# A change to a kernel

A Trainium2 kernel in raw Bass. Each change is traced through the code before it is run; then its result is given, and at the end why.

## The inputs

From the reference program:

~~~python
D_MODEL = 1024
BATCH = 1
SEQ = 256
DEPTH = 2
DEC_BATCH = 1
DEC_SEQ = 64
PAST_LEN = 512
CHUNK = 64
POOL_WINDOWS = (2, 4, 8, 16)
N_POOL_GROUPS = len(POOL_WINDOWS)
POOL_GW = D_MODEL // N_POOL_GROUPS
POOL_BUF = max(POOL_WINDOWS) - 1
WINDOW = 128
N_BACK = WINDOW // CHUNK
HEAD_DIM = 64
N_HEADS = D_MODEL // HEAD_DIM
N_KV_HEADS = 4
GROUP = N_HEADS // N_KV_HEADS
D_FF = 7 * D_MODEL // 2
N_EXPERTS = 8
TOP_K = 2
PLE_DIM = 256
EPS = 1e-6
N_A = DEPTH // 2
N_B = DEPTH - N_A
N_DENSE = (DEPTH + 1) // 2
N_MOE = DEPTH // 2
NEG = -1e30
kernel_name = 'yoco_pool_swa_sink_stream_step'
_drawn_inputs = setup_inputs
def setup_inputs(seed: int = 0) -> dict:
    key = jax.random.key(seed)
    ks = iter(jax.random.split(key, 40))
    f32 = jnp.float32
    def nrm(shape, scale=1.0):
        return jax.random.normal(next(ks), shape, f32) * scale
    kv_buf = _kv_buf_len()
    kvw = N_KV_HEADS * HEAD_DIM
    qw = N_HEADS * HEAD_DIM
    return {
        'x_prompt': nrm((BATCH, SEQ, D_MODEL)),
        'x_sample': nrm((DEC_BATCH, DEC_SEQ, D_MODEL)),
        'state_pool': nrm((N_A, DEC_BATCH, POOL_BUF, D_MODEL)),
        'cache_k': nrm((DEC_BATCH, kv_buf, N_KV_HEADS, HEAD_DIM)),
        'cache_v': nrm((DEC_BATCH, kv_buf, N_KV_HEADS, HEAD_DIM)),
        'p_prompt': nrm((DEPTH, BATCH, SEQ, PLE_DIM)),
        'p_sample': nrm((DEPTH, DEC_BATCH, DEC_SEQ, PLE_DIM)),
        'g_mix': 1.0 + nrm((DEPTH, D_MODEL), 0.05),
        'g_ffn': 1.0 + nrm((DEPTH, D_MODEL), 0.05),
        'g_ple': 1.0 + nrm((DEPTH, D_MODEL), 0.05),
        'g_kv': 1.0 + nrm((D_MODEL,), 0.05),
        'g_final': 1.0 + nrm((D_MODEL,), 0.05),
        'w_pool': nrm((N_A, N_POOL_GROUPS, POOL_GW, POOL_GW), POOL_GW ** -0.5),
        'pool_scale': 1.0 + nrm((N_A, D_MODEL), 0.1),
        'w_q': nrm((N_B, D_MODEL, qw), D_MODEL ** -0.5),
        'b_q': nrm((N_B, qw), 0.02),
        'w_k': nrm((D_MODEL, kvw), D_MODEL ** -0.5),
        'b_k': nrm((kvw,), 0.02),
        'w_v': nrm((D_MODEL, kvw), D_MODEL ** -0.5),
        'b_v': nrm((kvw,), 0.02),
        'w_o': nrm((N_B, qw, D_MODEL), qw ** -0.5),
        'sinks': nrm((N_B, N_HEADS), 0.5),
        'w1_dense': nrm((N_DENSE, D_MODEL, D_FF), D_MODEL ** -0.5),
        'w3_dense': nrm((N_DENSE, D_MODEL, D_FF), D_MODEL ** -0.5),
        'w2_dense': nrm((N_DENSE, D_FF, D_MODEL), D_FF ** -0.5),
        'w_router': nrm((N_MOE, D_MODEL, N_EXPERTS), D_MODEL ** -0.5),
        'b_router': nrm((N_MOE, N_EXPERTS), 0.01),
        'w1_moe': nrm((N_MOE, N_EXPERTS, D_MODEL, D_FF), D_MODEL ** -0.5),
        'w3_moe': nrm((N_MOE, N_EXPERTS, D_MODEL, D_FF), D_MODEL ** -0.5),
        'w2_moe': nrm((N_MOE, N_EXPERTS, D_FF, D_MODEL), D_FF ** -0.5),
        'w_ple_proj': nrm((DEPTH, PLE_DIM, D_MODEL), PLE_DIM ** -0.5),
        'w_ple_gate': nrm((DEPTH, D_MODEL, D_MODEL), D_MODEL ** -0.5),
    }
def setup_inputs(seed=0):
    import zlib
    import numpy as np
    out = dict(_drawn_inputs(seed))
    spreads = {}
    factors = {'g_ple': 2.957, 'b_q': 8.0, 'b_k': 3.053, 'sinks': 34.518, 'b_router': 4.858, 'b_v': 2.674}
    for name, (base, spread) in spreads.items():
        noise = np.random.default_rng([zlib.crc32(name.encode()), seed]).standard_normal(out[name].shape)
        drawn = base * np.exp(spread * noise) if base else spread * noise
        out[name] = __import__('jax').numpy.asarray(drawn.astype(out[name].dtype))
    for name, factor in factors.items():
        out[name] = (out[name] * factor).astype(out[name].dtype)
    return out
~~~

## The kernel

This version passes the check below. Parts that the changes do not touch are left out, as marked.

~~~python
import concourse.bass as bass
from concourse import mybir
from contextlib import ExitStack
F32 = mybir.dt.float32
F32R = mybir.dt.float32r
BF16 = mybir.dt.bfloat16
I32 = mybir.dt.int32
U32 = mybir.dt.uint32
ALU = mybir.AluOpType
ACT = mybir.ActivationFunctionType
AX = mybir.AxisListType
P = 128
D, TP, TS = 1024, 256, 64
T = TP + TS
KC = D // P
FF = 3584
FC = FF // P
NE = 8
# ... lines 19 to 24 left out
G_MIX0, G_FFN0, G_PLE0, G_KV, G_MIX1, G_FFN1, G_PLE1, G_FIN, POOL_SC, B_Q, B_K, B_V = range(12)
NVEC = 12
UNIT, NRAW, NSPL = 2048, 6, 3
Q_POOL = 0
Q_UP = 1
NUP = FF // 256
Q_DOWN = Q_UP + 2 * NUP
# ... lines 32 to 34 left out
Q_Q = Q_V + 1
Q_O = Q_Q + 4
Q_EMB = Q_O + 4
Q_MOE = Q_EMB + 1
# ... lines 39 to 44 left out
POS = {s: 2 * n for n, s in enumerate(SEQ)}
# ... lines 46 to 56 left out
RND = NU // NRAW
def build(nc, A):
    ctx = ExitStack()
    with ctx:
        def sb(name, shape, dt=F32):
            return ctx.enter_context(nc.sbuf_tensor("s_" + name, shape, dt))
        def sem(name):
            return ctx.enter_context(nc.semaphore(name))
        PS = ctx.enter_context(nc.psum_tensor("PS", [P, 8, 512], F32))
# ... lines 66 to 81 left out
        tri = sb("tri", [P, P])
        iota_i = sb("iota_i", [P, 16], I32)
        inv = sb("inv", [P, 16])
        iota = sb("iota", [P, T])
        wr = sb("wr", [P, KC, LGROUP])
        fold = sb("fold", [P, NE])
        br = sb("br", [P, NE])
# ... lines 89 to 95 stand in the diff
        top = sb("top", [P, 3, NE])
        topi = sb("topi", [P, 3, NE], U32)
# ... lines 98 to 104 stand in the diff
        rrest = sb("rrest", [P, 3])
        gpart = sb("gpart", [P, 3, NE, 3], BF16)
        grest = sb("grest", [P, 3, NE])
        Pm = sb("Pm", [P, 3, P], BF16)
        PT = sb("PT", [P, T], F32R)
        sn, gs = sb("sn", [P, 3]), sb("gs", [P, 2])
        ix, ixn, ixs = sb("ix", [P, 1], U32), sb("ixn", [P, 1], U32), sb("ixs", [P, 1], U32)
# ... lines 112 to 114 left out
        cnt = sb("cnt", [1, 4])
# ... lines 116 to 120 left out
        Ah3, Al3 = view(Ah, 0, KC * T, KC), view(Al, 0, KC * T, KC)
# ... lines 122 to 125 left out
        tail, head = view(G, 7 * D + 8 * BAND, 4 * TS, 4), view(G, 7 * D + 8 * BAND + 4 * TS, 16)
# ... lines 127 to 137 left out
        NKEY = TP + 128 + TS
# ... lines 139 to 162 left out
        hi_ready, lo_ready, unit_done = sem("hi_ready"), sem("lo_ready"), sem("unit_done")
        slots_freed = sem("slots_freed")
        yhalf_done = sem("yhalf_done")
        half_done, part_done, kv_left = sem("half_done"), sem("part_done"), sem("kv_left")
        consts, chain = sem("consts"), sem("chain")
# ... lines 168 to 175 left out
        score_done, max_ready, exp_done, p_ready = sem("score_done"), sem("max_ready"), sem("exp_done"), sem("p_ready")
        pT_done, pT_ready, pv_done, oh_ready, ol_ready = sem("pT_done"), sem("pT_ready"), sem("pv_done"), sem("oh_ready"), sem("ol_ready")
        fold_ready, part_logits, part_moved = sem("fold_ready"), sem("part_logits"), sem("part_moved")
        lg_done, top_ready, gexp_ready, sel_ready, pos_done, routed = (sem(n) for n in (
# ... lines 180 to 187 left out
        y_ready, y_summed, y_back, yT_done, y_added, stepped = (sem(n) for n in (
# ... lines 189 to 195 left out
        def _(sp):
# ... lines 197 to 249 left out
            for half in range(2):
                for t in range(3):
                    r, o = TS if t == 2 else P, 512 * half
# ... lines 253 to 257 left out
            with sp.Fori(0, m * NE + (NE - 1)) as i:
                for n in range(NRAW, NU):
                    expert(i % NE, n, i * RND)
                for n in range(NRAW):
                    load(Q_MOE + NU + n, A["w_moe"][bass.ds(((i + 1) % NE) * NU + n, 1)].rearrange("a p n -> p (a n)"), i * RND)
            last = m * (NE * RND) + (NE - 1) * RND
            for n in range(NRAW, NU):
                expert(NE - 1, n, last)
                if n == NBACK - 4:
                    sp.wait_ge(y_summed, m * (16 * NE) + (64 + 16 * (NE - 1)))
                    for t in range(3):
                        r = TS if t == 2 else P
                        sp.dma_start(yback[0:r, t, :], y_dram[P * t:P * t + r, :]).then_inc(y_back, 16)
            for n in range(4):
                load(Q_MOE + NU + n, A["w_trunk"][Q_MOE + n], last)
            for t in range(3):
                r = TS if t == 2 else P
                sp.wait_ge(yfirst_ready, t + 1)
                sp.wait_ge(ysecond_ready, t + 1)
                sp.dma_start(A["y"][P * t:P * t + r, :], yrows[0:r, t, :]).then_inc(y_stored, 16)
# ... lines 278 to 284 stand in the diff
            pool.memset(eps[:, :], EPS).then_inc(consts, 1)
            pool.iota(iota_i[:, :], pattern=[[1, 16]], base=1, channel_multiplier=0).then_inc(consts, 1)
            pool.dma_start(hrows[TS:TS + HIST, 2, :], A["hist"]).then_inc(hist_loaded, 16)
            steps = [0]
            def step(ins):
                steps[0] += 1
                ins.then_inc(built, 1)
                pool.wait_ge(built, steps[0])
            pool.wait_ge(consts, 3)
            pool.affine_select(out=ident[:, :], in_=ones[:, :], compare_op=ALU.is_equal, fill=0.0, base=0,
                               pattern=[[-1, P]], channel_multiplier=1).then_inc(consts, 1)
# ... lines 296 to 307 left out
            pool.iota(iota[:, :], pattern=[[1, T]], base=0, channel_multiplier=0,
                      allow_small_or_imprecise_dtypes=True).then_inc(consts, 1)
            pool.iota(slot[:, :], pattern=[[0, 1]], base=0, channel_multiplier=1,
                      allow_small_or_imprecise_dtypes=True).then_inc(consts, 1)
            pool.iota(tg[:, :, 0], pattern=[[0, 3]], base=0, channel_multiplier=1,
                      allow_small_or_imprecise_dtypes=True).then_inc(consts, 1)
            pool.iota(tg[:, :, 1], pattern=[[P, 3]], base=-T, channel_multiplier=0,
                      allow_small_or_imprecise_dtypes=True).then_inc(consts, 1)
# ... lines 316 to 328 stand in the diff
            pool.dma_start(A["pool_sample"], hrows[TS - HIST:TS, 2, :]).then_inc(pool_stored, 16)
            pool.wait_ge(unit_done, Q_PROJ + 1)
            pool.memset(xrow, 0.0).then_inc(consts, 1)
            pool.wait_ge(consts, NCONST + 2)
            for t in range(4):
                r = TS if t == 2 else P
                a = P * t - (P - TS if t == 3 else 0)
                pool.dma_start(y_dram[a:a + r, :], xrow[0:r, :]).then_inc(y_summed, 16)
            def gather_rows(count):
                pool.wait_ge(ix_ready, count)
                pool.sem_inc(fetch_begun, 1)
                pool.indirect_dma_start(xrow, None, rows_dram, bass.IndirectOffsetOnAxis(ix[:, 0:1], 0)).then_inc(xrow_loaded, 16)
# ... lines 341 to 352 left out
            pool.tensor_copy(gpart[:, :, :, 0], gate[:, :, :]).then_inc(gpart_ready, 1)
            pool.wait_ge(gpart_ready, 1)
            pool.tensor_tensor(grest[:, :, :], gate[:, :, :], gpart[:, :, :, 0], ALU.subtract).then_inc(gpart_ready, 1)
# ... lines 356 to 361 left out
            with pool.Fori(0, m * NE + (NE - 1)) as i:
# ... lines 363 to 367 left out
                pool.indirect_dma_start(y_dram, bass.IndirectOffsetOnAxis(ixs[:, 0:1], 0), yrow, None,
                                        compute_op=ALU.add).then_inc(y_summed, 16)
        @block.scalar
        def _(act):
# ... lines 372 to 375 left out
            def hi(q, r=0):
                act.wait_ge(raw_loaded[q % NRAW], r * 16 + 16 * (q // NRAW + 1))
                if q >= NSPL:
                    act.wait_ge(unit_done, r * NRAW + (q - NSPL + 1))
                for o in (0, UNIT // 2):
                    nc.scalar.activation(Sh[:, q % NSPL, o:o + UNIT // 2], raw[:, q % NRAW, o:o + UNIT // 2], ACT.Copy).then_inc(hi_ready, 1)
# ... lines 382 to 392 left out
            def root_columns(k):
                act.wait_ge(stat_done, k + 1)
                nc.scalar.activation(stdc[:, 0:2], PS[:, STATB[k], 0:2], ACT.Sqrt, bias=eps[:, :], scale=1.0 / D)
                nc.scalar.activation(stdc[0:TS, 2:3], PS[0:TS, STATB[k], 2:3], ACT.Sqrt, bias=eps[0:TS, :], scale=1.0 / D).then_inc(std_ready, 1)
# ... lines 397 to 401 left out
            def high_g(s, g, k, c0=0, c1=KC):
                for c in range(c0, c1):
                    act.wait_ge(x_ready, KC * (k - 1) + (c | (k == 1)) + 1)
                    nc.scalar.activation(operand(Ah, s, c), xT[:, c, :], ACT.Copy, scale=vec[:, g, c:c + 1]).then_inc(hh_ready, 1)
            act.wait_ge(consts, 2)
            table(ACT.Sqrt)
            for t in range(3):
                r = TS if t == 2 else P
                act.wait_ge(rows_loaded[t], 16)
                nc.scalar.activation(sq[0:r, D * (t % 2):D * (t % 2) + D], xrows[0:r, t, :], ACT.Square, accum_out=ssq[0:r, t:t + 1]).then_inc(ssq_ready, 1)
                act.wait_ge(ssq_ready, t + 1)
                nc.scalar.activation(std3[0:r, t:t + 1], ssq[0:r, t:t + 1], ACT.Sqrt, bias=eps[0:r, :], scale=1.0 / D).then_inc(std3_ready, 1)
            hi(0)
            for c in range(KC):
                act.wait_ge(band_done, c + 1)
                nc.scalar.activation(Ah3[:, c, :], PS[:, c, 0:T], ACT.Copy).then_inc(hh_ready, 1)
# ... lines 418 to 426 stand in the diff
                act.wait_ge(gu_ready, r * 6 + (2 * b + 2))
                nc.scalar.activation(sg, gmt, ACT.Silu).then_inc(silu_done, 2)
            def high_gu(d, src):
                o = GUOFF[d]
                nc.scalar.activation(view(Ah, o, 2 * T), src, ACT.Copy).then_inc(gh_ready, 1)
            def six_units(i, j0=0):
                for j in range(j0, 6):
                    if j % 2 == 0:
                        silu(i, j // 2)
                    hi(Q_UP + j + NSPL, i)
            hi(Q_UP + NSPL)
# ... lines 438 to 442 left out
            hi(28)
            hi(29)
            high_gu(0, G[:, 0:2 * T])
            silu(0, 13)
            hi(30)
            act.wait_ge(gu_ready, 2 * NUP + 2)
            act.wait_ge(unit_done, Q_DOWN)
            high_gu(1, G[:, 2 * T:4 * T])
            with act.Fori(0, 2) as i:
                for d in range(2, 8):
                    act.wait_ge(unit_done, i * 6 + (Q_DOWN + d - 2))
                    high_gu(d, G[:, bass.ds(i * (12 * T) + 2 * T * d, 2 * T)])
                    hi(Q_DOWN + d, i)
            hi(Q_PROJ)
            hi(Q_PROJ + 1)
# ... lines 458 to 460 left out
            def embedding(layer, q, n):
                if n < KC - 1:
                    act.wait_ge(part_done, 7 * (15 + layer) + n + 1)
                else:
                    act.wait_ge(unit_done, q + 1)
                c = ORDS[layer][n]
                nc.scalar.activation(ep3s[layer][:, c, :], PS[:, EBANK[n] if layer else c, 0:T], ACT.Copy).then_inc(eple_ready, 1)
            def gate_phase(layer, k, s, g, q, r, ahead):
                for c in range(KC):
                    high_g(s, g, k, c, c + 1)
# ... lines 471 to 502 left out
            act.wait_ge(unit_done, Q_PROJ + 5)
# ... lines 504 to 507 left out
            for c in range(KC):
                if c == KC - 1:
                    act.wait_ge(unit_done, Q_V + 1)
# ... lines 511 to 534 left out
            def exps(j):
# ... lines 536 to 547 left out
                nc.scalar.activation(st[:, o + 20:o + 25], st[:, o + 10:o + 15], ACT.Exp).then_inc(exp_done, 1)
            def high_o(j):
                act.wait_ge(pv_done, j + 1)
                nc.scalar.activation(Ah3[:, j, :], PS[:, PVBANK[j % 2], 0:T], ACT.Copy).then_inc(oh_ready, 1)
# ... lines 552 to 591 left out
            nc.scalar.activation(rt[:, :, 1], rt[:, :, 0], ACT.Exp).then_inc(gexp_ready, 1)
# ... lines 593 to 605 left out
            def turn(at, last):
# ... lines 607 to 609 left out
                for n in range(NU):
                    kind, b = SEQ[n // 2]
                    if n % 2 and kind == "g":
                        if b == 0:
                            act.wait_ge(gs_ready, at(1) + 1)
                        act.wait_ge(unit_done, at(NU) + (Q_MOE + n + 1))
# ... lines 616 to 623 left out
                    if n == NU - 1:
                        if not last:
                            act.wait_ge(unit_done, at(NU) + (Q_MOE + NU))
                            act.wait_ge(y_summed, at(16) + 64)
                        for hf in range(2):
                            if last:
                                if hf:
                                    act.wait_ge(unit_done, at(NU) + (Q_MOE + NU))
# ... lines 632 to 644 left out
        def _(pe):
            def mm(out, w, m, start, stop, **kw):
                return nc.tensor.matmul(out, w, m, start=start, stop=stop, **kw)
            def mm3(out, wh, wl, xh, xl, start, stop, **kw):
                mm(out, wh, xh, start, False, **kw)
                mm(out, wh, xl, False, False, **kw)
                return mm(out, wl, xh, False, stop, **kw)
            def unit(q, k, r=0):
                pe.wait_ge(lo_ready, r * NRAW + (q + 1))
                return (s[:, q % NSPL, :].rearrange("p (k n) -> p k n", k=k) for s in (Sh, Sl))
# ... lines 655 to 686 left out
            def pooled(g):
                wh, wl = unit(Q_POOL, KC)
                pe.wait_ge(hl_ready, 2 * g + 2)
                for c in (2 * g, 2 * g + 1):
# ... lines 691 to 693 left out
                    last.then_inc(unit_done if c == KC - 1 else part_done, 1)
# ... lines 695 to 700 left out
            pe.wait_ge(consts, NCONST)
            def up_unit(j, r=0):
                wh, wl = unit(Q_UP + j, KC, r)
# ... lines 704 to 714 left out
                last.then_inc(unit_done, 1)
            def chunk_by_chunk(q, banks, s, left=None):
# ... lines 717 to 725 left out
                last.then_inc(unit_done, len(banks))
            def first_units():
# ... lines 728 to 745 left out
                last.then_inc(unit_done, 2)
# ... lines 747 to 755 left out
            def down_unit(d, r=0):
                wh, wl = unit(Q_DOWN + d, 2, r)
# ... lines 758 to 760 left out
                for c in range(KC):
# ... lines 762 to 766 left out
                    last.then_inc(unit_done if c == KC - 1 else part_done, 1)
# ... lines 768 to 772 left out
            def embed(layer, q, ns):
                wh, wl = unit(q, 2)
                pe.wait_ge(pl_ready, layer + 1)
                pAh, pAl = (view(x, PA[layer], 2 * T, 2) for x in (Ah, Al))
                for n in ns:
# ... lines 778 to 789 left out
                    last.then_inc(unit_done if n == KC - 1 else part_done, 1)
            def gate_phase(layer, k, s, q, r):
# ... lines 792 to 794 left out
                for u in range(4):
                    wh, wl = unit(q + 1 + u, KC, r)
                    if layer and u == 0:
                        pe.wait_ge(eple_ready, KC * layer + max(order.index(0), order.index(1)) + 1)
                        for kk in range(KC):
                            pe.wait_ge(hl_ready, KC * s + kk + 1)
                            for f in range(2):
                                done = mm3(PS[:, f, 0:T], wh[:, kk, P * f:P * f + P], wl[:, kk, P * f:P * f + P], Ah3[:, kk, :], Al3[:, kk, :],
                                           kk == 0, kk == KC - 1, skip_group_check=True)
                                if f == 0 and kk == KC - 1:
                                    done.then_inc(half_done, 1)
                        done.then_inc(unit_done, 1)
                        continue
                    for f in range(2):
# ... lines 809 to 816 left out
                        dense(PS[:, c, 0:T], wh, wl, f, Ah3, Al3, (hl_ready, KC * s),
                              k if c == 2 and not layer else None).then_inc(unit_done if f else half_done, 1)
# ... lines 819 to 865 left out
            for u in range(4):
# ... lines 867 to 877 left out
                wh, wl = unit(Q_Q + u, KC)
                for f in range(2):
                    dense(PS[:, QBANK[u] + f, 0:T], wh, wl, f, Ah3, Al3, (hl_ready, 4 * KC)).then_inc(unit_done if f else half_done, 1)
                if u == 1:
                    pe.wait_ge(vT_ready, 2)
                    for t in range(3):
                        n = TS if t == 2 else P
# ... lines 885 to 899 left out
            def outputs(j):
                a = j // 4
                pe.wait_ge(pT_ready, 2 * j + 2)
                if j >= 2:
                    pe.wait_ge(ol_ready, j - 1)
                for step in range(5):
                    for b in range(2):
                        o, h, bank = 64 * b, 2 * (j % 2) + b, PVBANK[j % 2]
                        vc = slice(64 * (2 * a + b), 64 * (2 * a + b) + 64)
                        if step < 2:
                            mm(PS[o:o + 64, bank, P:2 * P], vv[:, step, vc], pTr[:, h, P * step:P * step + P], step == 0, step == 1, skip_group_check=True)
                        elif step == 2:
                            mm(PS[o:o + 64, bank, 0:P], vv[:, 0, vc], pTr[:, h, 2 * P:3 * P], True, True, skip_group_check=True)
                        elif step == 3:
                            mm(PS[o:o + 64, bank, TP:T], vv[:, 3, vc], pTr[:, 2 * (j % 2), 384 + o:384 + o + 64], True, False, skip_group_check=True)
# ... lines 915 to 920 stand in the diff
                    pe.wait_ge(exp_done, j + 1)
                    scores(j + 2)
# ... lines 923 to 929 stand in the diff
                    last = nc.tensor.transpose(PS[0:r, RBANK[t], P * q:P * q + P], hT[:, c, P * t:P * t + r], ident[:, :])
                    if q == 3:
                        last.then_inc(hrow_done, 1)
            def logits(k):
                o = LGROUP * (k % 4)
                return mm(PS[o:o + LGROUP, 7, 0:T], wr[:, k, :], hT[:, k, :], k < 4, k >= 4, skip_group_check=True)
            def folded():
                for t in range(3):
# ... lines 938 to 944 stand in the diff
                for f in range(2):
                    dense(PS[:, 2 * (u % 2) + f, 0:T], wh, wl, f, Ah3, Al3, (ol_ready, 0)).then_inc(unit_done if f else half_done, 1)
                    if u == 3 and f == 0:
                        pe.wait_ge(h_ready, 4)
                        for c in range(4):
                            row_blocks(c)
# ... lines 951 to 965 left out
            pe.wait_ge(sel_ready, 1)
            for t in range(4):
                for i in range(min(t, 2) + 1):
                    w = trib if i == t else onesb
                    last = mm(PS[:, 1, 8 * t:8 * t + 8], w[:, :], sel[:, i, :], i == 0, i == min(t, 2))
# ... lines 971 to 977 left out
            def slot_info():
                for t in range(3):
                    last = mm(PS[:, 1, 0:8], Pm[:, t, :], tg[:, t, :], t == 0, t == 2)
# ... lines 981 to 983 left out
            for t in range(3):
                last = mm(PS[:, 1, 0:2], Pm[:, t, :], tg[:, t, 0:2], t == 0, t == 2)
# ... lines 986 to 996 left out
            def turn(at, last):
                def up(kind, b, h):
# ... lines 999 to 1006 left out
                    wh, wl = unit(Q_MOE + n, 4, at(RND))
# ... lines 1008 to 1010 left out
                    done.then_inc(unit_done, 1)
# ... lines 1012 to 1017 left out
                def down(b, h):
# ... lines 1019 to 1022 left out
                    wh, wl = unit(Q_MOE + POS["d", b] + h, 2, at(RND))
                    if last and b == NBK - 1 and h == 1:
                        for hf in range(2):
# ... lines 1026 to 1029 left out
                            done.then_inc(unit_done if hf else yhalf_done, 1)
# ... lines 1031 to 1038 left out
                    done.then_inc(unit_done, 1)
# ... lines 1040 to 1079 left out
        def _(v):
            links = [0]
            def link(ins):
                links[0] += 1
                ins.then_inc(chain, 1)
                v.wait_ge(chain, links[0])
            def lo(q, r=0):
                for half in range(2):
                    v.wait_ge(hi_ready, r * (2 * NRAW) + (2 * q + half + 1))
                    o = half * (UNIT // 2)
                    last = nc.vector.tensor_tensor(Sl[:, q % NSPL, o:o + UNIT // 2], raw[:, q % NRAW, o:o + UNIT // 2],
                                                   Sh[:, q % NSPL, o:o + UNIT // 2].bitcast(F32), ALU.subtract)
                last.then_inc(lo_ready, 1)
# ... lines 1093 to 1097 left out
            def low_g(s, g, c):
                v.wait_ge(hh_ready, KC * s + c + 1)
                nc.vector.scalar_tensor_tensor(out=operand(Al, s, c), in0=xT[:, c, :], scalar=vec[:, g, c:c + 1], in1=operand(Ah, s, c).bitcast(F32),
                                               op0=ALU.mult, op1=ALU.subtract).then_inc(hl_ready, 1)
            def tree(k):
# ... lines 1103 to 1106 left out
                nc.vector.tensor_tensor(q3[:, 0, :], q3[:, 0, :], q3[:, 1, :], ALU.add).then_inc(sum_ready, 1)
            def added(k, c):
                v.wait_ge(sq_ready, KC * k + c + 1)
                ins = nc.vector.tensor_tensor(squared(k)[:, 0, :], squared(k)[:, 0, :], squared(k)[:, c, :], ALU.add)
# ... lines 1111 to 1117 left out
            v.wait_ge(consts, 3)
            link(nc.vector.tensor_copy(st[:, 0:16], iota_i[:, :]))
            nc.vector.reciprocal(inv[:, :], st[:, 0:16]).then_inc(inv_ready, 1)
            v.wait_ge(head_ready, 1)
            link(nc.vector.tensor_tensor(head, head, ident[:, 0:16], ALU.subtract))
            def band(g, w):
# ... lines 1124 to 1126 left out
                nc.vector.tensor_copy(tail[0:TS, g, :], steady[0:TS, g, 0:TS])
                nc.vector.tensor_copy(tail[TS:TS + HIST, g, :], steady[TS:TS + HIST, g, BAND - TS:BAND]).then_inc(bands, 1)
            def normed(t):
                r = TS if t == 2 else P
                v.wait_ge(std3_ready, t + 1)
                link(nc.vector.reciprocal(rs[0:r, t:t + 1], std3[0:r, t:t + 1]))
                v.wait_ge(g_loaded, 16)
                nc.vector.scalar_tensor_tensor(out=hrows[0:r, t, :], in0=xrows[0:r, t, :], scalar=rs[0:r, t:t + 1], in1=gB[0:r, :],
                                               op0=ALU.mult, op1=ALU.mult).then_inc(hrows_ready, 1)
# ... lines 1136 to 1142 left out
            lo(0)
            for c in range(KC):
                v.wait_ge(hh_ready, c + 1)
                low(Al3[:, c, :], PS[:, c, 0:T], Ah3[:, c, :], hl_ready)
            lo(1)
            v.wait_ge(vec_loaded, 16)
            for c in range(KC):
                if c == 4:
                    for d in range(4):
                        low_g(1, G_FFN0, d)
                    lo(2)
                if c % 4 == 0:
                    v.wait_ge(x_loaded[c // 4], 16)
                if c < KC - 1:
                    v.wait_ge(part_done, c + 1)
                else:
                    v.wait_ge(unit_done, Q_POOL + 1)
                nc.vector.scalar_tensor_tensor(out=xT[:, c, :], in0=PS[:, c, 0:T], scalar=vec[:, POOL_SC, c:c + 1],
                                               in1=xT[:, c, :], op0=ALU.mult, op1=ALU.add).then_inc(x_ready, 1)
# ... lines 1162 to 1169 stand in the diff
            nc.vector.reduce_sum(fold[:, :], ident[:, :].rearrange("p (g e) -> p e g", g=4)[:, 0:NE, :], AX.X).then_inc(fold_ready, 1)
            v.wait_ge(pool_stored, 32)
            def glu_dense(r, b, out):
                bank = 6 if isinstance(r, int) and r == 0 and b == 1 else 2
                v.wait_ge(silu_done, r * 6 + (2 * b + 4))
                nc.vector.tensor_tensor(sg, sg, rstd2, ALU.mult).then_inc(sgr_ready, 1)
                v.wait_ge(sgr_ready, r * 3 + (b + 1))
                v.wait_ge(unit_done, r * 6 + (Q_UP + 2 * b + 2))
                nc.vector.tensor_tensor(out, sg, PS[:, bank:bank + 2, 0:T], ALU.mult).then_inc(gu_ready, 2)
            def gate_scaled(r, b):
                bank = 4 if isinstance(r, int) and r == 0 and b == 1 else 0
                v.wait_ge(silu_done, r * 6 + (2 * b + 2))
                v.wait_ge(unit_done, r * 6 + (Q_UP + 2 * b + 1))
                nc.vector.tensor_tensor(gmt, PS[:, bank:bank + 2, 0:T], rstd2, ALU.mult).then_inc(gm_ready, 1)
            def six_units(i, at, j0=0):
                for j in range(j0, 6):
# ... lines 1186 to 1189 left out
                    lo(Q_UP + j + NSPL, i)
            lo(Q_UP + NSPL)
            gate_scaled(0, 0)
            six_units(0, j0=1, at=lambda b: view(G, 2 * T * b, 2 * T, 2))
            with v.Fori(1, 4) as i:
                six_units(i, lambda b: G[:, bass.ds(i * (6 * T) + 2 * T * b, 2 * T)].rearrange("p (k n) -> p k n", k=2))
# ... lines 1196 to 1198 left out
            lo(28)
            glu_dense(0, 12, guT[:, 24:26, :])
            lo(29)
# ... lines 1202 to 1204 left out
            lo(30)
# ... lines 1206 to 1208 left out
            with v.Fori(0, 2) as i:
                for d in range(2, 8):
                    v.wait_ge(gh_ready, i * 6 + (d + 1))
                    low_gu(d, G[:, bass.ds(i * (12 * T) + 2 * T * d, 2 * T)])
                    lo(Q_DOWN + d, i)
            lo(Q_PROJ)
# ... lines 1215 to 1217 left out
            for c in range(KC):
                if c < KC - 1:
                    v.wait_ge(part_done, 7 * NUP + c + 1)
                else:
                    v.wait_ge(unit_done, Q_PROJ)
                nc.vector.tensor_tensor(xT[:, c, :], xT[:, c, :], PS[:, (c + 4) % 8, 0:T], ALU.add).then_inc(x_ready, 1)
# ... lines 1224 to 1226 left out
            def gate_phase(layer, k, s, g, q, r, ahead):
# ... lines 1228 to 1233 left out
                def gate_normed(c):
                    if c % 2:
                        v.wait_ge(unit_done, r * NRAW + (q + 2 + c // 2))
                    else:
                        v.wait_ge(half_done, 12 * layer + c // 2 + 1)
                    nc.vector.tensor_tensor(sig[:, c % 2, :], PS[:, c, 0:T], rstd[:, :], ALU.mult).then_inc(gsc_ready, 1)
                def gated(d):
# ... lines 1241 to 1243 left out
                    nc.vector.tensor_tensor(xT[:, d, :], xT[:, d, :], gtm[:, d % 2, :], ALU.add).then_inc(x_ready, 1)
# ... lines 1245 to 1286 left out
            for a in range(2):
                nc.vector.tensor_tensor(hT[:, 2 * a:2 * a + 2, :], PS[:, 2 * a:2 * a + 2, 0:T], rstd2, ALU.mult).then_inc(kvs_ready, 1)
# ... lines 1289 to 1291 left out
            def query_scaled(u):
                if u >= 2:
                    v.wait_ge(q_ready, 2 * u - 2)
                v.wait_ge(unit_done, Q_Q + u + 1)
                nc.vector.tensor_tensor(hT[:, 4 + 2 * (u % 2):6 + 2 * (u % 2), :], PS[:, QBANK[u]:QBANK[u] + 2, 0:T], rstd2,
                                        ALU.mult).then_inc(qs_ready, 1)
# ... lines 1298 to 1304 left out
            nc.vector.tensor_copy(vv[0:TS, 2, :], PS[0:TS, 1, 0:256]).then_inc(v_ready, 1)
# ... lines 1306 to 1325 left out
            def probabilities(j):
                b0, o = 2 * (j % 2), 25 * (j % 2)
                acc, es = st[:, o + 15:o + 20], st[:, o + 20:o + 25]
                v.wait_ge(exp_done, j + 1)
# ... lines 1330 to 1332 left out
                for h in range(2):
                    nc.vector.tensor_scalar(pp[:, b0 + h, 0:256], pp[:, b0 + h, 0:256], acc[:, h:h + 1], None, ALU.mult)
                    nc.vector.tensor_scalar(pp[:, b0 + h, 256:384], pp[:, b0 + h, 256:384], acc[:, 2 + h:3 + h], None, ALU.mult).then_inc(p_ready, 1)
            def low_o(j):
                v.wait_ge(oh_ready, j + 1)
                low(Al3[:, j, :], PS[:, PVBANK[j % 2], 0:T], Ah3[:, j, :], ol_ready)
# ... lines 1339 to 1349 left out
            lo(Q_O + 1)
            lo(Q_O + 2)
            lo(Q_O + 3)
            for u in range(4):
                for c in (2 * u, 2 * u + 1):
                    if c % 2:
                        v.wait_ge(unit_done, Q_O + u + 1)
                    else:
                        v.wait_ge(half_done, 9 + u)
                    nc.vector.tensor_tensor(xT[:, c, :], xT[:, c, :], PS[:, c % 4, 0:T], ALU.add).then_inc(x_ready, 1)
                    if c >= 2:
                        added(4, c - 1)
                if u < 2:
                    lo(Q_O + u + 4)
# ... lines 1364 to 1366 left out
            link(nc.vector.reciprocal(rsc[0:TS, 2:3], stdc[0:TS, 2:3]))
            v.sem_inc(rs_ready, 1)
            v.wait_ge(consts, NCONST + 2)
            v.wait_ge(lg_done, 1)
            for t in range(3):
                r = TS if t == 2 else P
                last = nc.vector.scalar_tensor_tensor(out=lg[0:r, t, :], in0=PS[0:r, 7, NE * t:NE * t + NE], scalar=rsc[0:r, t:t + 1],
                                                      in1=br[0:r, :], op0=ALU.mult, op1=ALU.add)
            link(last)
            for t in range(3):
                last = nc.vector.max(top[:, t, :], lg[:, t, :])
            link(last)
            for t in range(3):
# ... lines 1380 to 1402 stand in the diff
            def low_x(hf, count):
                v.wait_ge(xh_ready, count)
                low(view(Al, 512 * hf, 512), PS[:, 1 + 3 * hf, :], view(Ah, 512 * hf, 512), xl_ready)
            def take_slots(count):
                v.wait_ge(slots_done, count)
                nc.vector.reduce_sum(sn[:, 0:1], PS[:, 1, 0:2], AX.X)
                nc.vector.reduce_sum(sn[:, 1:3], PS[:, 1, 2:8].rearrange("p (a b) -> p a b", a=2), AX.X).then_inc(sn_ready, 1)
                v.wait_ge(sn_ready, count)
                nc.vector.tensor_scalar(ix[:, :], sn[:, 0:1], float(T), float(T - 1), ALU.add, ALU.min).then_inc(ix_ready, 1)
            def place_slots(count):
                nc.vector.scalar_tensor_tensor(out=empty[:, :], in0=sn[:, 0:1], scalar=0.0, in1=slot[:, :],
                                               op0=ALU.is_ge, op1=ALU.mult).then_inc(empty_ready, 1)
                v.wait_ge(empty_ready, count)
                nc.vector.scalar_tensor_tensor(out=ixn[:, :], in0=sn[:, 0:1], scalar=float(T), in1=empty[:, :],
                                               op0=ALU.add, op1=ALU.add).then_inc(ixn_ready, 1)
            def use_gates(count):
# ... lines 1419 to 1426 stand in the diff
            nc.vector.tensor_scalar(ix[:, :], sn[:, 0:1], float(T), float(T - 1), ALU.add, ALU.min).then_inc(ix_ready, 1)
            v.wait_ge(gexp_ready, 1)
            link(nc.vector.tensor_scalar(rt[:, :, 0], rt[:, :, 1], 1.0, None, ALU.add))
            link(nc.vector.reciprocal(rt[:, :, 0], rt[:, :, 0]))
            link(nc.vector.tensor_tensor(rt[:, :, 0], rt[:, :, 0], rsc[:, :], ALU.mult))
            link(nc.vector.tensor_tensor(rt[:, :, 1], rt[:, :, 1], rt[:, :, 0], ALU.mult))
            nc.vector.tensor_tensor(gate[:, :, :], gate[:, :, :], column(0), ALU.mult)
            link(nc.vector.tensor_tensor(oh[:, :, :], oh[:, :, :], column(1), ALU.mult))
            nc.vector.tensor_tensor(gate[:, :, :], gate[:, :, :], oh[:, :, :], ALU.add).then_inc(gate_ready, 1)
            nc.vector.tensor_scalar(cnt[0:1, 1:2], cnt[0:1, 0:1], float(P), None, ALU.is_gt)
            link(nc.vector.tensor_scalar(cnt[0:1, 2:3], cnt[0:1, 0:1], float(2 * P), None, ALU.is_gt))
            link(nc.vector.tensor_tensor(cnt[0:1, 3:4], cnt[0:1, 1:2], cnt[0:1, 2:3], ALU.add))
            nc.vector.tensor_copy(extra[0:1, 0:1], cnt[0:1, 3:4]).then_inc(routed, 1)
# ... lines 1440 to 1442 left out
            nc.vector.tensor_scalar(posm[:, :, 0:1], posm[:, :, 0:1], float(-P), None, ALU.add).then_inc(stepped, 1)
            v.wait_ge(slots_done, 1)
            nc.vector.reduce_sum(sn[:, 1:3], PS[:, 1, 2:8].rearrange("p (a b) -> p a b", a=2), AX.X).then_inc(sn_ready, 1)
            v.wait_ge(sn_ready, 1)
            lo(Q_O + 6)
# ... lines 1448 to 1451 left out
            lo(Q_O + 7)
            v.wait_ge(routed, 1)
            m = v.value_load(extra[0:1, 0:1], min_val=0, max_val=2)
            def turn(at, last, following=None):
# ... lines 1456 to 1459 left out
                for n in range(NU):
                    kind, b = SEQ[n // 2]
                    if n % 2 and kind == "u":
                        v.wait_ge(msilu_done, at(NBK) + (b + 1))
                        v.wait_ge(unit_done, at(NU) + (Q_MOE + n + 1))
                        nc.vector.tensor_tensor(gum[:, b % 2, :], sgm[:, b % 2, :], PS[:, 3 + 2 * (b % 2), :], ALU.mult).then_inc(gum_ready, 1)
                    if n % 2 == 0 and kind == "u" and b:
                        low_t(b - 1)
                    if last:
                        if n == 0:
                            nc.vector.tensor_scalar(PT[:, :], iota[:, :], -float(T), sn[:, 0:1], ALU.add, ALU.is_equal).then_inc(PT_ready, 1)
                        if n % 2 == 0 and 0 <= n - NBACK < 2 * KC:
                            c = (n - NBACK) // 2
                            v.wait_ge(yT_done, c + 1)
                            nc.vector.tensor_tensor(xT[:, c, :], xT[:, c, :], PS[:, 1, 0:T], ALU.add).then_inc(y_added, 1)
# ... lines 1475 to 1490 left out
                    if n == NU - 1:
                        if last:
                            for hf in range(2):
                                v.wait_ge(yh_ready, hf + 1)
                                nc.vector.scalar_tensor_tensor(out=view(ysl, 512 * hf, 512), in0=PS[:, 6 + hf, :], scalar=gs[:, 0:1],
                                                               in1=view(ysh, 512 * hf, 512).bitcast(F32),
                                                               op0=ALU.mult, op1=ALU.subtract).then_inc(yl_ready, 1)
# ... lines 1498 to 1505 left out
            for c in range(KC):
                v.wait_ge(scat_done, c + 1)
                nc.vector.tensor_tensor(xT[:, c, :], xT[:, c, :], PS[:, c, 0:T], ALU.add).then_inc(x_ready, 1)
# ... lines 1509 to 1519 left out
            for t in range(3):
                r = TS if t == 2 else P
                v.wait_ge(hrow_done, 10 + t)
                nc.vector.tensor_scalar(yrows[0:r, t, 512:D], PS[0:r, 3 + t, :], rsc[0:r, t:t + 1], None, ALU.mult).then_inc(ysecond_ready, 1)
# ... lines 1524 to 1597 left out
~~~

## The check

Each version is built for the chip and then run in the instruction-level simulator with its race detector on. The run must end, and the outputs must be finite and agree with the reference within bounds. A version can fail by a data race, a semaphore race, a deadlock, NaN or inf, wrong values, a read of memory that it has not written, or a refusal by the build. The simulator fills memory that was never written with NaN and refuses most reads of bytes that still belong to an earlier tile.

## Change 1, to the kernel above

~~~diff
--- before.py
+++ after.py
@@ -89,7 +89,6 @@
         stdc, rsc = sb("stdc", [P, 3]), sb("rsc", [P, 3])
         onesb = sb("onesb", [P, P], BF16)
         trib = sb("trib", [P, P], BF16)
-        valid = sb("valid", [P, 3, NE])
         sinks = sb("sinks", [P, 40])
         st = sb("st", [P, 50])
         lg = sb("lg", [P, 3, NE])
@@ -98,7 +97,6 @@
         rt = sb("rt", [P, 3, 4])
         oh = sb("oh", [P, 3, NE])
         gate = sb("gate", [P, 3, NE])
-        eq = sb("eq", [P, 3, NE])
         sel = sb("sel", [P, 3, NE], BF16)
         posm = sb("posm", [P, 3, NE])
         tg = sb("tg", [P, 3, 8], BF16)
@@ -278,7 +276,7 @@
             sp.wait_ge(pool_stored, 32)
             sp.wait_ge(kv_stored, 80)
             sp.wait_ge(y_stored, 48)
-        NCONST = 13
+        NCONST = 12
         @block.gpsimd
         def _(pool):
             pool.memset(ones[:, :], 1.0).then_inc(consts, 1)
@@ -316,13 +314,11 @@
             pool.wait_ge(consts, 4)
             pool.affine_select(out=tri[:, :], in_=ones[:, :], compare_op=ALU.is_gt, fill=0.0, base=0,
                                pattern=[[1, P]], channel_multiplier=-1).then_inc(consts, 1)
-            pool.memset(valid[:, :, :], 1.0).then_inc(consts, 1)
+            pool.memset(rt[:, 2, 2:4], -1.0).then_inc(consts, 1)
             pool.memset(onesb[:, :], 1.0).then_inc(consts, 1)
             pool.wait_ge(consts, 11)
             pool.tensor_copy(trib[:, :], tri[:, :]).then_inc(consts, 1)
             pool.wait_ge(consts, 12)
-            pool.memset(valid[TS:P, 2, :], 0.0).then_inc(consts, 1)
-            pool.wait_ge(consts, 13)
             pool.memset(lg[:, :, :], 0.0).then_inc(consts, 1)
             pool.wait_ge(hrows_ready, 3)
             pool.dma_start(A["pool_prompt"], hrows[P - HIST:P, 1, :]).then_inc(pool_stored, 16)
@@ -418,9 +414,10 @@
             hi(1)
             hi(2)
             act.wait_ge(vec_loaded, 16)
-            high_g(1, G_FFN0, 1)
+            high_g(1, G_FFN0, 1, 0, 4)
+            hi(3)
+            high_g(1, G_FFN0, 1, 4, KC)
             squares(1, 0, KC)
-            hi(3)
             root(1)
             def silu(r, b):
                 act.wait_ge(gm_ready, r * 3 + (b + 1))
@@ -915,6 +912,13 @@
                         else:
                             last = mm(PS[o:o + 64, bank, TP:T], vv[0:64, 2, vc], pTr[0:64, 2 * (j % 2) + 1, 384 + o:384 + o + 64], False, True, skip_group_check=True)
                 last.then_inc(pv_done, 1)
+            def projected(f, k0, k1):
+                wh, wl = unit(Q_O, KC)
+                for k in range(k0, k1):
+                    pe.wait_ge(ol_ready, k + 1)
+                    last = mm3(PS[:, f, 0:T], wh[:, k, P * f:P * f + P], wl[:, k, P * f:P * f + P], Ah3[:, k, :], Al3[:, k, :],
+                               k == 0, k == KC - 1, skip_group_check=True)
+                return last
             for j in range(KC):
                 if j < KC - 2:
                     pe.wait_ge(q_ready, j + 3)
@@ -923,7 +927,17 @@
                 transposed(j)
                 if j:
                     outputs(j - 1)
+                if j == KC - 3:
+                    pe.wait_ge(exp_done, KC - 1)
+                    projected(0, 0, 2)
+                    projected(1, 0, 1)
+                if j == KC - 2:
+                    projected(1, 1, 2)
             outputs(KC - 1)
+            projected(0, 2, KC - 2)
+            projected(1, 2, KC - 1)
+            projected(0, KC - 2, KC).then_inc(half_done, 1)
+            projected(1, KC - 1, KC).then_inc(unit_done, 1)
             def row_blocks(c):
                 for t in range(3):
                     r, q = TS if t == 2 else P, c % 4
@@ -938,7 +952,7 @@
                     r = TS if t == 2 else P
                     last = mm(PS[0:r, 7, NE * t:NE * t + NE], std[:, P * t:P * t + r], fold[:, :], True, True)
                 last.then_inc(lg_done, 1)
-            for u in range(4):
+            for u in range(1, 4):
                 wh, wl = unit(Q_O + u, KC)
                 if u >= 2:
                     pe.wait_ge(x_ready, 3 * KC + 2 * u - 2)
@@ -1162,8 +1176,8 @@
                 if c > 4:
                     low_g(1, G_FFN0, c - 1)
             low_g(1, G_FFN0, KC - 1)
+            lo(3)
             tree(1)
-            lo(3)
             norm(1)
             link(nc.vector.memset(rsc[:, :], 1.0))
             v.wait_ge(consts, 4)
@@ -1380,23 +1394,22 @@
                 last = nc.vector.max_index(topi[:, t, :], top[:, t, :], lg[:, t, :])
             link(last)
             nc.vector.tensor_tensor(rt[:, :, 0], top[:, :, 1], top[:, :, 0], ALU.subtract).then_inc(top_ready, 1)
-            link(nc.vector.tensor_copy(rt[:, :, 2:4], topi[:, :, 0:2]))
+            nc.vector.tensor_copy(rt[:, 0:2, 2:4], topi[:, 0:2, 0:2])
+            link(nc.vector.tensor_copy(rt[0:TS, 2, 2:4], topi[0:TS, 2, 0:2]))
             numbers = iota[:, None, 0:NE].broadcast_to([P, 3, NE])
             def column(c):
                 return rt[:, :, c:c + 1].broadcast_to([P, 3, NE])
             nc.vector.tensor_tensor(gate[:, :, :], numbers, column(2), ALU.is_equal)
             link(nc.vector.tensor_tensor(oh[:, :, :], numbers, column(3), ALU.is_equal))
-            link(nc.vector.tensor_tensor(eq[:, :, :], gate[:, :, :], oh[:, :, :], ALU.add))
-            nc.vector.tensor_tensor(sel[:, :, :], eq[:, :, :], valid[:, :, :], ALU.mult).then_inc(sel_ready, 1)
+            nc.vector.tensor_tensor(sel[:, :, :], gate[:, :, :], oh[:, :, :], ALU.add).then_inc(sel_ready, 1)
             v.wait_ge(pos_done, 1)
-            link(nc.vector.scalar_tensor_tensor(out=posm[:, :, :], in0=PS[:, 1, 0:24].rearrange("p (t e) -> p t e", t=3), scalar=1.0,
-                                                in1=sel[:, :, :], op0=ALU.add, op1=ALU.mult))
-            nc.vector.tensor_scalar(posm[:, :, :], posm[:, :, :], -1.0, None, ALU.add).then_inc(stepped, 1)
-            link(nc.vector.reduce_max(cnt[0:1, 0:1], PS[0:1, 1, 24:32], AX.X))
+            nc.vector.scalar_tensor_tensor(out=posm[:, :, :], in0=PS[:, 1, 0:24].rearrange("p (t e) -> p t e", t=3), scalar=1.0,
+                                           in1=sel[:, :, :], op0=ALU.add, op1=ALU.mult).then_inc(stepped, 1)
+            most = nc.vector.reduce_max(cnt[0:1, 0:1], PS[0:1, 1, 24:32], AX.X)
             def one_hots(e, steps):
                 v.wait_ge(stepped, steps)
                 for t in range(3):
-                    nc.vector.tensor_scalar(Pm[:, t, :], iota[:, 0:P], posm[:, t, bass.ds(e, 1)], None, ALU.is_equal)
+                    nc.vector.tensor_scalar(Pm[:, t, :], iota[:, 1:P + 1], posm[:, t, bass.ds(e, 1)], None, ALU.is_equal)
                 nc.vector.tensor_copy(tg[:, :, 2:5], gpart[:, :, bass.ds(e, 1), :]).then_inc(P_ready, 1)
                 v.wait_ge(P_ready, steps)
                 nc.vector.tensor_scalar(posm[:, :, bass.ds(e, 1)], posm[:, :, bass.ds(e, 1)], float(-P), None, ALU.add).then_inc(stepped, 1)
@@ -1419,8 +1432,9 @@
                 nc.vector.tensor_copy(gs[:, :], sn[:, 1:3]).then_inc(gs_ready, 1)
             v.wait_ge(stepped, 1)
             for t in range(3):
-                last = nc.vector.tensor_scalar(Pm[:, t, :], iota[:, 0:P], posm[:, t, 0:1], None, ALU.is_equal)
+                last = nc.vector.tensor_scalar(Pm[:, t, :], iota[:, 1:P + 1], posm[:, t, 0:1], None, ALU.is_equal)
             last.then_inc(number_ready, 1)
+            link(most)
             v.wait_ge(number_done, 1)
             nc.vector.reduce_sum(sn[:, 0:1], PS[:, 1, 0:2], AX.X).then_inc(number_taken, 1)
             v.wait_ge(number_taken, 1)
~~~

### Trace

1. The hunks in order.
- `valid` and `eq` are removed from SBUF.
- `NCONST` goes from 13 to 12.
- Pool: `memset(valid, 1.0)` becomes `memset(rt[:, 2, 2:4], -1.0)`; the second `valid` memset and `wait_ge(consts, 13)` go.
- ScalarE: `hi(3)` moves between the two halves of `high_g(1, G_FFN0, 1)`; touches `Sh` slot 0, `unit_done`, `hi_ready`.
- TensorE: new `projected` runs unit `Q_O` into PSUM banks 0 and 1, partly inside the attention loop; uses `ol_ready`, `lo_ready`, `exp_done`, `half_done`, `unit_done`.
- The `Q_O` loop starts at u = 1.
- VectorE: `lo(3)` moves before `tree(1)`.
- VectorE routing: the `rt` copy is split, `sel = gate + oh`, `posm` keeps its +1, `iota[:, 1:P + 1]`, `link(most)` is deferred.

2. Count of `consts`. Printed before the hunk: ones, eps, iota_i, ident (4), four iotas (8). Then tri (9), rt memset (10), onesb (11), wait 11, trib (12), wait 12, lg (13), xrow (14). `NCONST + 2` = 14 is the full total. The old total was 15 = 13 + 2, so the printed lines account for every increment. `pe.wait_ge(consts, NCONST)` at 12: Pool waits for 12 before issuing the lg memset, so 12 means exactly the first twelve. The removed wait for 13 guarded only the `valid` memset; lg still follows a wait for 12.

3. Who writes `rt[TS:P, 2, 2:4]` before `column(2)` reads it? The Pool memset, increment 10. VectorE passes `v.wait_ge(consts, NCONST + 2)` before the router, which orders both the read and the overwrite of `rt[0:TS, 2, 2:4]`. In tile 2, other printed writes touch only columns 0 and 1 of `rt`. `numbers` holds 0..7, never −1, so `gate`, `oh` and `sel` are 0 on rows 64..127 of tile 2, as `valid` produced for `sel`. Top-1 and top-2 indices differ, so the sum is 0 or 1, exact in bf16.

4. The first `rt` copy carries no semaphore; the second is linked. The Trainium skill, VectorE: DVE Perf Modes, says a same-engine read-after-write is stale without a semaphore or an intervening DVE instruction. Here both lie between the first copy and `gate`: the second copy and its `chain` wait. `sel` reads `gate` and `oh` after `link(oh)`, the same pair as `eq` had. Both inputs start at partition 0.

5. `posm` values. Old: (pos + 1)·sel − 1 against 0..127. New: (pos + 1)·sel against 1..128; `iota` has T = 320 columns, so index 128 is in bounds. Token at pos 0: 1 matches column 0. Pos 127: 128 matches column 127. Pos 128: 129, no match until −128 gives 1. Unselected: 0, then −128, never matched. `stepped` still gets one increment, now on the writer itself, and `v.wait_ge(stepped, 1)` precedes the `Pm` reads. The arithmetic is unchanged.

6. `link(most)`. The increment is attached to `reduce_max`; the wait is emitted after the `Pm` instructions. Does another `link` come between? `one_hots`, `low_x`, `take_slots`, `place_slots`, `use_gates` are only definitions, and no link is executed there, so the `chain` count stays in sequence. `cnt[0:1, 0:1]` is read after that wait. TensorE next writes `PS[:, 1, 0:2]`; formerly `reduce_max` had completed before `Pm`. Now `number_ready` comes from a VectorE instruction three places later. The TensorE wait is in lines left out.

7. `hi(3)` on ScalarE waits `raw_loaded[3] >= 16` and `unit_done >= 1`, the end of the pool unit, which needs `hl_ready` 8 and `lo(0)`, all earlier. Before it now stand `high_g` c = 0..3, waiting `x_ready` 2, 2, 4, 4, given by VectorE c = 0..3. VectorE at c = 4 needs `hh_ready` 9..12 and `hi_ready` 6, both issued before `hi(3)`. After it, c = 4..7 wait `x_ready` 6, 6, 8, 8; VectorE gives `x_ready` c + 1 before `low_g(c − 1)`, so no cycle forms. `hi_ready` order remains 0, 1, 2, 3. At that moment `unit_done` cannot exceed 1, since the next units need `hl_ready` from later `high_g` chunks.

8. `lo(3)` waits `hi_ready` 7 and 8, which `hi(3)` gives without needing `tree(1)`. Its write to `Sl` slot 0 is ordered after the pool unit's reads through `hi(3)`'s `unit_done` wait. `squares` now follows `hi(3)` and `tree(1)` follows `lo(3)`; the two orders agree.

9. `projected` coverage. Bank 0: k 0–1, 2–5, 6–7. Bank 1: k 0, 1, 2–6, 7. Each k once; `start` only at k = 0, `stop` only at k = 7. Increments: `half_done` once, `unit_done` once, as u = 0 gave; VectorE waits `half_done` 9 and `unit_done` Q_O + 1. Waits: at j = 5 `ol_ready` 1 and 2, after `outputs(4)`, which itself waited for 3. After `outputs(7)`: `ol_ready` 3..8, each following a `pv_done` already issued.

10. Does `unit(Q_O, KC)` at j = 5 block? It needs `lo_ready >= Q_O + 1`. The printed `lo(Q_O + 1)` follows the VectorE attention loop; `lo(Q_O)` is not printed there and lies in lines left out, as does `hi(Q_O)`. Its slot needs `unit_done >= Q_O − 2`, given by query unit u = 1. A hang would need `lo(Q_O)` behind VectorE work, or `hi(Q_O)` behind ScalarE work, for j ≥ 5; the printed lines do not show that.

11. Are banks 0 and 1 free from j = 5 onward? At j = 5 the loop waits `exp_done` 6 and issues `scores(7)`, the last. `exp_done >= 7` means `exps(6)` is finished, so the even-parity score banks are released, while `scores(7)` holds the odd ones. A start from another group in bank 0 or 1 would clear the written-bits, per the Trainium skill, PSUM — Partial Sum Buffer. `scores`, `transposed` and `PVBANK` are left out. The added wait matches even scores in banks 0 and 1, and no printed line writes these banks in between. Bank 1's read into `vv` precedes `outputs(0)`, which consumes `vv`.

12. Neighbours. `projected` reads `Ah3[:, k]`, `Al3[:, k]` while ScalarE writes `Ah3[:, j]` for larger j: disjoint chunks, each read behind `ol_ready` k + 1, which follows `oh_ready`. VectorE adds bank 0 after `half_done` 9 while TensorE writes bank 1, a different bank. u = 1 uses banks 2 and 3; u = 2 reuses 0 and 1 behind `x_ready` 26. Skipping u = 0 drops no printed wait.

13. Weighing. Counts, indices and values close in steps 2 to 9 and 12. No printed line yields a fault. The riskiest new access is the open accumulation in banks 0 and 1 during attention, closed by `pe.wait_ge(exp_done, KC - 1)` as far as printed; the residual risks are that bank use, the place of `lo(Q_O)`, and the bank 1 read by `most`. The version is expected to pass.

Verdict before the run: it passes the check (chance of passing: 77 in 100).

### Result

The version passed the check. It also gave the right result on a Trainium2 chip.

## Why change 1 passed

A near version failed with a data race:

~~~text
RaceCondition: Serialization hazard (Pool instruction with Q7 core 4 writing SBUF partitions 64-79 then Pool instruction with Q7 core 0 writing SBUF partitions 64-79): the earlier instruction is Pool instruction #32 and engine Pool is only synchronized with Pool instructions through #27 when the current instruction issues; two Q7 cores both reading, or both writing, the same 16 SBUF partitions at the same time can corrupt data and hang the Pool engine (seen on trn2 hardware). Make the Pool engine wait for the earlier instruction's completion before it issues the current one.
Earlier instruction:
[cut]
~~~

From that version to this one:

~~~diff
--- before.py
+++ after.py
@@ -315,5 +315,5 @@
             pool.affine_select(out=tri[:, :], in_=ones[:, :], compare_op=ALU.is_gt, fill=0.0, base=0,
                                pattern=[[1, P]], channel_multiplier=-1).then_inc(consts, 1)
-            pool.memset(rt[TS:P, 2, 2:4], -1.0).then_inc(consts, 1)
+            pool.memset(rt[:, 2, 2:4], -1.0).then_inc(consts, 1)
             pool.memset(onesb[:, :], 1.0).then_inc(consts, 1)
             pool.wait_ge(consts, 11)
@@ -1406,4 +1406,5 @@
             nc.vector.scalar_tensor_tensor(out=posm[:, :, :], in0=PS[:, 1, 0:24].rearrange("p (t e) -> p t e", t=3), scalar=1.0,
                                            in1=sel[:, :, :], op0=ALU.add, op1=ALU.mult).then_inc(stepped, 1)
+            most = nc.vector.reduce_max(cnt[0:1, 0:1], PS[0:1, 1, 24:32], AX.X)
             def one_hots(e, steps):
                 v.wait_ge(stepped, steps)
@@ -1434,5 +1435,5 @@
                 last = nc.vector.tensor_scalar(Pm[:, t, :], iota[:, 1:P + 1], posm[:, t, 0:1], None, ALU.is_equal)
             last.then_inc(number_ready, 1)
-            link(nc.vector.reduce_max(cnt[0:1, 0:1], PS[0:1, 1, 24:32], AX.X))
+            link(most)
             v.wait_ge(number_done, 1)
             nc.vector.reduce_sum(sn[:, 0:1], PS[:, 1, 0:2], AX.X).then_inc(number_taken, 1)
~~~

The riskiest line is the Pool memset that replaces `valid`. Only rows `TS:P` of tile 2 need −1, yet the change writes `pool.memset(rt[:, 2, 2:4], -1.0)` over all 128 partitions; VectorE later overwrites `rt[0:TS, 2, 2:4]`, behind `v.wait_ge(consts, NCONST + 2)`.

The deciding rule comes from the message: two Q7 cores writing the same 16 SBUF partitions at once can corrupt data and hang Pool, unless Pool waits in between; the message speaks of partitions, not of bytes or tensors. Cores are counted from the operand's start partition. The Trainium skill, GPSIMD Engine Reference, adds that consecutive Pool instructions are no barrier between cores.

The near version's `pool.memset(rt[TS:P, 2, 2:4], -1.0)` starts at partition 64, so core 0 writes 64-79. The message names core 4 there earlier. That is likely the `affine_select` into `tri`, directly before it: start 0, 4 × 16 = 64, and no wait between them. With start 0, `tri`, `rt` and `onesb` give each core the same partitions, so no two cores meet. The old kernel's `pool.memset(valid[TS:P, 2, :], 0.0)` also started at 64, but stood between `pool.wait_ge(consts, 12)` and `pool.wait_ge(consts, 13)`. The near version on a chip: not run.

The trace in hindsight. Steps 2 to 9 closed the counts correctly, but no step tested the start partition of the new memset against its Pool neighbours, the risk the near version exposes; step 3 checked only the values and the order of the memset before VectorE's read and overwrite.

Step 2 is right in "guarded only the `valid` memset" but does not say against what: that wait held the `lg` memset (start 0, core 4 on 64-79) apart from the start-64 `valid` memset (core 0 there). It can go because that memset goes.

Steps 6, 10 and 11 rested on left-out lines; step 11 guessed the score banks. The run settles them for the simulated schedule: no hang at `unit(Q_O, KC)`, no race reported on banks 0 and 1, right values.

To carry over. When a change adds or moves a GpSimd compute instruction, compare its operand's start partition with the Pool instructions whose completion Pool has not yet waited for. A start such as `TS` puts another Q7 core on the same 16 partitions, so beside a Pool instruction that also writes (or also reads) them it needs either that neighbour's start partition or a wait or an explicit drain between the two.
